# A change to a kernel

A Trainium2 kernel in raw Bass. Each change is traced through the code before it is run; then its result is given, and at the end why.

## The inputs

From the reference program:

~~~python
D_MODEL = 2048
BATCH = 1
SEQ = 256
DEPTH = 1
DEC_BATCH = 8
DEC_SEQ = 4
PAST_LEN = 2048
PAGE_SIZE = 128
D_MIX = D_MODEL
D_RG = D_MIX // 2
D_SC = D_MIX - D_RG
RG_HEADS = 16
RG_HEAD_DIM = D_RG // RG_HEADS
RG_CONV_W = 4
RG_C = 8.0
SC_GROUPS = 16
SC_CONV_W = 3
D_IN = 2 * D_RG + 3 * D_SC
N_MEM = 256
XA_HEADS = 4
XA_HEAD_DIM = D_MODEL // XA_HEADS
N_GROUPS = 4
EXPERTS_PER_GROUP = 4
N_EXPERTS = N_GROUPS * EXPERTS_PER_GROUP
TOP_K = 2
D_FF = D_MODEL // 4
EPS = 1e-6
kernel_name = "hymba_rglru_shortconv_memxattn_hmoe_step"
~~~

The reference program's inputs, by name, type and shape:

~~~text
x_prompt: float32 [1, 256, 2048]
x_sample: float32 [8, 4, 2048]
state_rglru_h: float32 [1, 8, 1024]
state_rglru_conv: float32 [1, 8, 3, 1024]
state_sconv: float32 [1, 8, 2, 1024]
cache_mem_k: float32 [1, 8, 256, 4, 512]
cache_mem_v: float32 [1, 8, 256, 4, 512]
mem_prompt: float32 [1, 256, 2048]
norm_mix: float32 [1, 2048]
w_in: float32 [1, 2048, 5120]
rg_conv_w: float32 [1, 4, 1024]
rg_conv_b: float32 [1, 1024]
rg_w_a: float32 [1, 16, 64, 64]
rg_b_a: float32 [1, 1024]
rg_w_x: float32 [1, 16, 64, 64]
rg_b_x: float32 [1, 1024]
rg_lambda: float32 [1, 1024]
sc_conv_w: float32 [1, 3, 1024]
norm_rg_out: float32 [1, 1024]
norm_sc_out: float32 [1, 1024]
w_out: float32 [1, 2048, 2048]
norm_xattn: float32 [1, 2048]
norm_mem: float32 [1, 2048]
xa_w_q: float32 [1, 2048, 2048]
xa_w_k: float32 [1, 2048, 2048]
xa_w_v: float32 [1, 2048, 2048]
xa_w_o: float32 [1, 2048, 2048]
norm_moe: float32 [1, 2048]
router_group_w: float32 [1, 2048, 4]
router_group_b: float32 [1, 4]
router_expert_w: float32 [1, 2048, 16]
router_expert_b: float32 [1, 16]
expert_w_gate: float32 [1, 16, 2048, 512]
expert_w_up: float32 [1, 16, 2048, 512]
expert_w_down: float32 [1, 16, 512, 2048]
norm_final: float32 [2048]
~~~

## The kernel

This version passes the check below. Parts that the changes do not touch are left out, as marked.

~~~python
import math
from contextlib import ExitStack
import numpy as np
import concourse.bass as bass
from concourse import mybir
ALU = mybir.AluOpType
ACT = mybir.ActivationFunctionType
AX = mybir.AxisListType
F32 = mybir.dt.float32
I32 = mybir.dt.int32
P = 128
D = 2048
DB = D // P
TP = 256
NB, ST = 8, 4
T = TP + NB * ST
RG = D // 2
GB = RG // P
CW, SW = 4, 3
NM = 256
NH = 4
HB = DB // NH
NG, EG = 4, 4
NE = NG * EG
TOP_K = 2
# ... lines 26 to 29 left out
XP = TP + NB * (CW - 1 + ST) + CW - 1
XO = XP - (CW - 1)
UP = TP + NB * (SW - 1 + ST) + SW - 1
UO = UP - (SW - 1)
SLOTS = 8
TW = 512
KT = 4
RAW = 4
TH = T // 2
C = 64
NJ = 2 * -(-((TOP_K * T + NE * (C - 1)) // C) // 2)
NOWHERE = 1000
ROWS, _r = {}, 0
for _n, _c in (("norm_mix", 2), ("norm_xattn", 2), ("norm_mem", 2), ("norm_moe", 2), ("rg_conv_w", CW),
               ("rg_conv_b", 1), ("rg_b_a", 1), ("rg_b_x", 1), ("rg_lambda", 1), ("sc_conv_w", SW),
               ("norm_rg_out", 1), ("norm_sc_out", 1), ("state_rglru_conv", NB * (CW - 1)),
               ("state_rglru_h", NB), ("state_sconv", NB * (SW - 1)), ("norm_final", 2)):
    ROWS[_n] = _r
    _r += _c
# ... lines 49 to 55 stand in the diff
               ("w_v", 16), ("w_o", 16), ("moe", 24)):
    TILE[_n] = _t
    _t += _c
UNIT, _u = {}, 0
# ... lines 60 to 73 stand in the diff
for _n, _c in (("w_in", 4), ("w_mid", 2), ("w_last", 4), ("w_out", 4), ("w_q", 4), ("w_o", 4)):
    GROUP[_n] = _g
    _g += _c
SUMS, _s = {}, 0
# ... lines 78 to 84 left out
PROMPT_KEYS, PROMPT_VALUES = [0, 1], 4 * NB + 2
class Count:
    def __init__(self, sem):
        self.sem, self.n, self.i, self.per = sem, 0, None, 0
# ... lines 89 to 104 left out
def build(nc, a, o):
    ctx = ExitStack()
    with ctx:
        def sb(name, shape, dt=F32):
            return ctx.enter_context(nc.sbuf_tensor(name, shape, dt))
        def sem(name):
            return ctx.enter_context(nc.semaphore(name))
        tiles = sb("tiles", [P, SLOTS * KT * TW + 1408])
# ... lines 113 to 117 left out
        hT = sb("hT", [P, DB, T])
# ... lines 119 to 121 left out
        ident = sb("ident", [P, P])
        mean_d = sb("mean_d", [P, 32])
        mean_g = sb("mean_g", [P, 32])
        ones = sb("ones", [P, P])
        rstd = sb("rstd", [P, 2, T])
        small = sb("small", [P, 8, GB])
        consts = sb("consts", [P, 8])
# ... lines 129 to 131 left out
        expert_of = sb("expert_of", [1, NJ], I32)
        seq_select = sb("seq_select", [P, NH * NB])
        seq_mask = sb("seq_mask", [P, NB])
        loops = sb("loops", [1, 1], I32)
        A = sb("A", [P, 17088])
        def cut(at, *shape):
            n = math.prod(shape)
            v = A[:, at:at + n]
            if len(shape) == 2:
                v = v.rearrange("p (a b) -> p a b", b=shape[1])
            if len(shape) == 3:
                v = v.rearrange("p (a b c) -> p a b c", b=shape[1], c=shape[2])
            return v, at + n
        x_nat, at = cut(0, 3, D)
        pack, _ = cut(10240, RG)
        mem_nat, _ = cut(12072, 2, D)
        rgx, at = cut(0, GB, XP)
        gelu, at = cut(at, GB, T)
        scb, at = cut(at, GB, T)
        usc, at = cut(at, GB, UP)
        xc, at = cut(at, GB, XO)
        HG = GB // 2
        gr, at = cut(at, HG, XO)
        gi, at = cut(at, HG, XO)
        ge, at = cut(at, HG, XO)
        gE, at = cut(at, HG, XO)
        mem_sums, _ = cut(13864, 3 * 8, P)
        sq_mix, _ = cut(GB * XP, DB, T)
        h_sums_out, _ = cut(DB * T, 3 * 8, TH)
        uc, _ = cut(0, GB, UO)
        wbd = kv_stage[:, :, :, :].rearrange("p a b c -> p (a b c)").rearrange("p (a b c) -> p a b c", a=2, b=GB)
        sq_res, _ = cut(DB * T, DB, T)
        qT = hT
        h_res, at = cut(0, DB, T)
        oT = h_res
        kT, at = cut(at, DB, NM)
        h_sums_q, _ = cut(13864 - 3 * 8 * TH, 3 * 8, TH)
        pr_prompt, at = cut(at, 2 * NH, NM)
        pT_prompt, at = cut(at, 2, NH * TP)
        pr, at = cut(at, NM)
        pT, at = cut(at, 2, P)
        st_prompt, at = cut(at, 4, 2 * NH)
        st, at = cut(at, 8)
        o_nat, at = cut(at, TW)
        assert at <= 13864
        A_all, A = A, mT[:, :, :].rearrange("p a b -> p (a b)")
        lg, at = cut(0, 3, NG + NE)
        gt, at = cut(at, 3, 20 * 4)
        same_logit, at = cut(at, NG + NE)
        gate16, at = cut(at, 3, NE)
        mask16, at = cut(at, 3, NE)
        posm, at = cut(at, 3, NE)
        w4, at = cut(at, 4)
        tab, at = cut(at, 6, NE)
        cmp, at = cut(at, NX, NE)
        jt, at = cut(at, 5, NX)
        job_first, at = cut(at, NJ)
        shifted, at = cut(at, 2, 4)
# ... lines 190 to 214 stand in the diff
        value_pair_sums = h_flat[:, 4096:4608].rearrange("p (j n) -> p j n", j=2)
        value_both_sums = pair_sums[:, :, :].rearrange("p j n -> p (j n)")[:, 0:TW].rearrange("p (j n) -> p j n", j=2)
        rstd_flat = rstd[:, :, :].rearrange("p a n -> p (a n)")
        diag = rstd_flat[:, 0:3 * P].rearrange("p (c n) -> p c n", c=3)
# ... lines 219 to 228 stand in the diff
        ps = ctx.enter_context(nc.psum_tensor("ps", [P, 8, 512], F32))
        ring_loaded = [sem(f"ring_loaded{s}") for s in range(SLOTS)]
        tile_used = sem("tile_used")
        unit_done = sem("unit_done")
        half_free = [sem("half0_free"), sem("half1_free")]
        x_loaded = [sem(f"x_loaded{c}") for c in range(3)]
        mem_loaded, pack_loaded, wbd_loaded, wr_loaded = map(
            sem, ("mem_loaded", "pack_loaded", "wbd_loaded", "wr_loaded"))
        squared, mean_root, diag_ready, mem_diag_ready = map(sem, ("squared", "mean_root", "diag_ready", "mem_diag_ready"))
        first_queries_ready = sem("first_queries_ready")
        xattn_root, logits_in, stat_out, token_root, token_rstd_ready = map(
            sem, ("xattn_root", "logits_in", "stat_out", "token_root", "token_rstd_ready"))
        consts_set, wbd_zeroed, wr_zeroed = map(sem, ("consts_set", "wbd_zeroed", "wr_zeroed"))
        partial_ready = sem("partial_ready")
        dve_step, pool_step = sem("dve_step"), sem("pool_step")
# ... lines 244 to 246 left out
        combined, memory_combined, mem_summed = sem("combined"), sem("memory_combined"), sem("mem_summed")
        root_ready = sem("root_ready")
        xc_ready, pads_ready = sem("xc_ready"), sem("pads_ready")
        lam_in, lam_exp = sem("lam_in"), sem("lam_exp")
        clamp_ready, exp_ready, mult_in_ready, mult_ready, scanned = map(
            sem, ("clamp_ready", "exp_ready", "mult_in_ready", "mult_ready", "scanned"))
        kv_stored = [sem("kv_stored0"), sem("kv_stored1")]
        states_ready, states_stored = sem("states_ready"), sem("states_stored")
        max_ready, probs_scaled = sem("max_ready"), sem("probs_scaled")
        cache_loaded = [sem(f"cache_loaded{n}") for n in range(CACHE_SLOTS)]
        turned, low_turn_out, high_turn_out = sem("turned"), sem("low_turn_out"), sem("high_turn_out")
        scored, scores_out, probs_turned, probs_out = map(sem, ("scored", "scores_out", "probs_turned", "probs_out"))
        weighted, weighted_out, headed, o_turned = map(sem, ("weighted", "weighted_out", "headed", "o_turned"))
        gate_in, gate_exp, mask_ready, jobs_ready = map(sem, ("gate_in", "gate_exp", "mask_ready", "jobs_ready"))
# ... lines 261 to 267 stand in the diff
            return gt[:, :, 4 * n:4 * n + w]
        def gates_unit(h, n):
            return UNIT[("gates", "gates_b")[h]] + n
        def gain(name, b):
            return vec[:, b % GB, ROWS[name] + b // GB:ROWS[name] + b // GB + 1]
        def plus(n, i, per):
            return n if i is None else n + i * per
        def start_unit(pe, u, i=None, per=0):
            if u >= 2:
                pe.wait_ge(half_free[u % 2], plus(2 * (u // 2), i, per))
        def read_out(eng, u, i=None, per=0):
            eng.wait_ge(half_free[u % 2], plus(2 * (u // 2) + 2, i, per))
        def after_event(eng, e, i=None, per=0):
            eng.wait_ge(unit_done, plus(e + 1, i, per))
        def after_tile(eng, t, i=None, per=0):
            eng.wait_ge(tile_used, plus(t + 1, i, per))
        def bank(u, b):
            return ps[:, 4 * (u % 2) + b, :]
        def half(u, n=T, banks=4):
            return ps[:, 4 * (u % 2):4 * (u % 2) + banks, 0:n]
        def from_banks(u, n=P):
            return ps[:, 4 * (u % 2):4 * (u % 2) + 4, :].rearrange("p b (k n) -> p b k n", k=4)[:, :, :, 0:n]
        def quads(x):
            return x.rearrange("p (b k) n -> p b k n", k=4)
        def wait_tile(pe, t, i=None, per=8):
            pe.wait_ge(ring_loaded[t % SLOTS], plus(16 * (t // SLOTS + 1), i, 16 * per // SLOTS))
        def tile_of(t):
            slot = t % 2 if TILE["w_v"] <= t < TILE["w_o"] else t % RAW
            return ring[:, slot, :].rearrange("p (k n) -> p k n", k=KT)
        def summed(name, j):
            slot = j % 2 if name in ("w_q", "w_v") else j % RAW
# ... lines 299 to 313 left out
        def attention_bank(b, n=1):
            first = 4 * ((UNIT["values"] + 1) % 2) + b
            return ps[:, first, :] if n == 1 else ps[:, first:first + n, :]
        def heads_banks(h):
            first = (4 * ((UNIT["heads"] + 1) % 2), 4 * (UNIT["heads"] % 2))[h in (1, 2)] + 2 * (h == 2)
# ... lines 319 to 327 left out
            return attention_bank(2 - 2 * c, 2)
        def one(u, x, n):
            return ps[:, 4 * (u % 2) + x // 512, x % 512:x % 512 + n]
        def group_unit(name, g, mp):
# ... lines 332 to 341 stand in the diff
            return w.rearrange("(g k p) m -> g p k m", k=KT, p=P)
        w_in, w_out, w_q, w_k, w_v, w_o = (tiles_of(a[n][0]) for n in (
            "w_in", "w_out", "xa_w_q", "xa_w_k", "xa_w_v", "xa_w_o"))
        e_gate = a["expert_w_gate"][0].rearrange("e (p g k) f -> e g p k f", k=KT, p=P)
        e_up = a["expert_w_up"][0].rearrange("e (p g k) f -> e g p k f", k=KT, p=P)
# ... lines 347 to 352 stand in the diff
            for c in range(2):
                sp.dma_start(x_nat[:, c, :], a["x_prompt"][0, c * P:(c + 1) * P, :]).then_inc(x_loaded[c], 16)
            sp.dma_start(x_nat[0:NB * ST, 2, :], a["x_sample"].rearrange("b t d -> (b t) d")).then_inc(x_loaded[2], 16)
            def load_mem_and_gates():
                sp.dma_start(mem_nat[:, :, :], a["mem_prompt"][0].rearrange("(c p) d -> p c d", p=P)).then_inc(mem_loaded, 16)
                sp.wait_ge(wbd_zeroed, 1)
                for n, weights in enumerate(("rg_w_a", "rg_w_x")):
                    for e in range(2):
                        src = a[weights][0].rearrange("(b two) i j -> two i b j", two=2)[e]
                        sp.dma_start(wbd[64 * e:64 * e + 64, n, :, 64 * e:64 * e + 64], src).then_inc(wbd_loaded, 16)
# ... lines 363 to 431 left out
            for half_sem in kv_stored:
                sp.wait_ge(half_sem, 16 * 3)
            cache_load(PROMPT_VALUES, mem_out[1][:, :, 0:2 * TW])
            sp.wait_ge(wr_zeroed, 1)
            sp.dma_start(wr[:, :, 0:NG], a["router_group_w"][0].rearrange("(b p) g -> p b g", p=P)).then_inc(wr_loaded, 16)
            sp.dma_start(wr[:, :, NG:NG + NE], a["router_expert_w"][0].rearrange("(b p) g -> p b g", p=P)).then_inc(wr_loaded, 16)
            sp.dma_start(rbias[:, 0:NG], a["router_group_b"][0].partition_broadcast(P)).then_inc(wr_loaded, 16)
            sp.dma_start(rbias[:, NG:], a["router_expert_b"][0].partition_broadcast(P)).then_inc(wr_loaded, 16)
            t = TILE["w_o"]
            load_matrix("w_o", w_o, 2, [(tile_used, t - 1), (tile_used, t), (weighted, NB), (headed, 2)]
# ... lines 442 to 448 stand in the diff
                        for half_sem in kv_stored:
# ... lines 450 to 456 stand in the diff
                    moe_load(m + j, src, i)
            def down_tiles(experts, m, i=None):
# ... lines 459 to 477 stand in the diff
                if c < 2:
                    sp.dma_start(o["y_prompt"][0, c * P:(c + 1) * P, :], y_nat[:, c, :]).then_inc(y_stored, 16)
                else:
                    sp.dma_start(o["y_sample"].rearrange("b t d -> (b t) d"), y_nat[0:NB * ST, 2, :]
                                 ).then_inc(y_stored, 16)
            sp.wait_ge(y_stored, 16 * 3)
        @block.gpsimd
        def _(pool):
            nc.gpsimd.memset(ident[:, :], 0.0).then_inc(pool_step, 1)
            pool.wait_ge(pool_step, 1)
            nc.gpsimd.affine_select(out=ident[:, :], in_=ident[:, :], compare_op=ALU.not_equal, fill=1.0, base=0,
                                    pattern=[[-1, P]], channel_multiplier=1).then_inc(consts_set, 1)
            nc.gpsimd.memset(mean_d[:, :], 1.0 / (32 * D)).then_inc(consts_set, 1)
# ... lines 491 to 496 left out
            nc.gpsimd.affine_select(out=seq_select[:, :], in_=ones[:, 0:NH * NB], compare_op=ALU.is_gt, fill=0.0, base=1,
                                    pattern=[[-ST, NH * NB]], channel_multiplier=1).then_inc(consts_set, 1)
            pool.wait_ge(consts_set, 7)
            nc.gpsimd.affine_select(out=seq_select[:, :], in_=seq_select[:, :], compare_op=ALU.is_gt, fill=0.0, base=ST,
                                    pattern=[[ST, NH * NB]], channel_multiplier=-1).then_inc(consts_set, 1)
# ... lines 502 to 543 left out
            pool.wait_ge(tile_used, TILE["w_o"])
            nc.gpsimd.memset(wr[:, :, :], 0.0).then_inc(wr_zeroed, 1)
            nc.gpsimd.affine_select(out=before[:, :], in_=ones[:, :], compare_op=ALU.is_gt, fill=0.0, base=0,
                                    pattern=[[1, P]], channel_multiplier=-1).then_inc(consts_set, 1)
            nc.gpsimd.iota(place_iota[:, :, :], pattern=[[0, 2], [1, C]], base=0, channel_multiplier=0,
                           allow_small_or_imprecise_dtypes=True).then_inc(consts_set, 1)
            pool.wait_ge(consts_set, 10)
            nc.gpsimd.tensor_copy(before_rep[0:NB * ST, :].rearrange("p (r t) -> p r t", r=4),
# ... lines 552 to 558 stand in the diff
            def turn(u, src_of, rows, blocks=DB):
                start_unit(pe, u)
                for b in range(blocks):
                    t = nc.tensor.transpose(bank(u, b // 4)[:, b % 4 * P:b % 4 * P + rows], src_of(b),
                                            ident[0:rows, 0:rows])
                t.then_inc(unit_done, 1)
            pe.wait_ge(consts_set, 6)
            pe.wait_ge(pack_loaded, 16 * 16)
            turn(UNIT["pack"], lambda b: pack[0:NROWS, b * P:(b + 1) * P], NROWS, GB)
            def turn_x(u, c):
                rows = P if c < 2 else NB * ST
# ... lines 570 to 578 left out
            for c in range(3):
                rows = P if c < 2 else NB * ST
# ... lines 581 to 830 left out
            def route(g):
                pe.wait_ge(h_ready, 4 * HREADY["moe"] + g + 1)
                for k in range(4 * g, 4 * g + 4):
                    c = 32 * (k % 4)
                    mm(bank(u, 0)[c:c + 32, 0:T], wr[:, k, :], hT[:, k, :], start=(k < 4), stop=(k >= DB - 4))
                pe.wait_ge(squares_ready, 5 + g + 1)
                for k in range(4 * g, 4 * g + 4):
# ... lines 838 to 849 stand in the diff
            start_unit(pe, UNIT["h_tok"])
            turn_tokens(0, range(12))
            route(3).then_inc(unit_done, 1)
            turn_tokens(0, range(12, 16)).then_inc(unit_done, 1)
            pe.wait_ge(logits_in, 1)
            pe.wait_ge(stat_out, 1)
            for c in range(3):
                own = rstd[:, 0, c * P:(c + 1) * P] if c < 2 else rstd[:, 1, 0:P]
                mm(bank(u, 2)[:, 32 * c:32 * c + NG + NE], own, same_logit[:, :], start=True, stop=True)
                m = mm(bank(u, 2)[:, 32 * c + 20:32 * c + 21], stat_sum[:, c * P:(c + 1) * P], ones[:, 0:1], start=True, stop=True)
# ... lines 860 to 897 stand in the diff
                        b = KT * g + k
                        for n in range(2):
                            m = mm(ps[C * n:C * n + C, BRANCH_BANK, :], xe[:, b, C * s:C * s + C],
                                   moe_tile(t + 2 * g + n).rearrange("p (k n) -> p k n", k=KT)[:, k, :],
                                   start=(b == 0), stop=(b == DB - 1))
                    m.then_inc(tile_used, 2)
# ... lines 904 to 910 left out
            def turn_act():
# ... lines 912 to 914 left out
                m.then_inc(unit_done, 1)
            def scatter_bank(q):
                return 4 * ((q + 1) % 2)
            def pair(i, last):
# ... lines 919 to 934 stand in the diff
                    for s in range(2):
                        wait_moe_tile(pe, 16 + 2 * k + s, i)
                    for b in range(4):
                        for s in range(2):
# ... lines 939 to 974 stand in the diff
                rows = P if c < 2 else NB * ST
                u = UNIT["y"] + c
                start_unit(pe, u)
                for b in range(DB):
# ... lines 979 to 982 left out
                m.then_inc(unit_done, 1)
        @block.scalar
        def _(act):
            fn, copy = nc.scalar.activation, nc.scalar.copy
            for name, rows in (("norm_mix", 2), ("norm_xattn", 2), ("norm_mem", 2), ("norm_moe", 2), ("rg_conv_w", CW),
# ... lines 988 to 990 left out
                src = a[name]
                if name == "norm_final":
                    src = src.rearrange("(r c) -> r c", c=RG)
                elif name.startswith("norm") and rows == 2:
                    src = src[0].rearrange("(r c) -> r c", c=RG)
                elif name in ("state_rglru_conv", "state_sconv"):
                    src = src[0].rearrange("b r c -> (b r) c")
                elif len(src.shape) == 3:
                    src = src[0]
# ... lines 1000 to 1002 left out
            for c in range(3):
                rows = P if c < 2 else NB * ST
# ... lines 1005 to 1138 left out
            for s in range(NB):
                act.wait_ge(max_ready, 3 + s)
                fn(pr[:, :], attention_bank(2)[:, 0:NM], ACT.Exp, bias=st[:, 1:2], scale=SCALE,
                   accum_out=st[:, 2:3]).then_inc(scores_out, 1)
                if s < NB - 1:
                    keys_out(8 * (s + 2), range(6))
                    if s % 2 == 0:
# ... lines 1146 to 1185 stand in the diff
            def pair(i, last):
                e = EVENT["moe"]
                after_event(act, e, i, PE_EVENTS)
# ... lines 1189 to 1209 stand in the diff
                rows = P if c < 2 else NB * ST
                u = UNIT["y"] + c
                after_event(act, EVENT["y"] + c, n_loops, PE_EVENTS)
                copy(y_nat[0:rows, c, 0:2 * TW].rearrange("p (a b) -> p a b", a=2), half(u, TW, 2)[0:rows]
                     ).then_inc(half_free[u % 2], 1)
        @block.vector
        def _(dve):
            step = Count(dve_step)
            v = nc.vector
            tt, ts, stt = v.tensor_tensor, v.tensor_scalar, v.scalar_tensor_tensor
            def then(ins):
                step.tick(ins)
                dve.wait_ge(dve_step, step.value())
# ... lines 1223 to 1226 left out
            def make_diag(c):
                rows = P if c < 2 else NB * ST
# ... lines 1229 to 1619 left out
            then(tt(G(18, 1), G(18, 1), G(17, 1), ALU.mult))
            then(tt(G(14), G(14), over(G(18, 1), 4), ALU.mult))
            then(tt(G(11), G(11), G(14), ALU.add))
            for c in range(3):
# ... lines 1624 to 1637 stand in the diff
            then(ts(extra, counts, float(C), None, ALU.is_gt))
# ... lines 1639 to 1645 stand in the diff
            ts(loops[0:1, 0:1], jt[0:1, 3, 0:1], float(NE // 2 - 1), None, ALU.add).then_inc(jobs_ready, 1)
            over_e = ends.unsqueeze(1).broadcast_to([P, NX, NE])
            then(tt(cmp[:, :, :], over_e, iota_g.unsqueeze(2).broadcast_to([P, NX, NE]), ALU.is_le))
            then(v.tensor_reduce(jt[:, 0, :], cmp[:, :, :], AX.X, ALU.add))
# ... lines 1650 to 1654 left out
            then(ts(jt[:, 0, :], jt[:, 0, :], float(NE - 1), None, ALU.min))
            v.tensor_copy(expert_of[0:1, 0:NE], place_iota[0:1, 0, 0:NE])
            v.tensor_copy(expert_of[0:1, NE:NJ], jt[0:1, 0, :]).then_inc(jobs_ready, 1)
            dve.wait_ge(jobs_ready, 2)
# ... lines 1659 to 1672 stand in the diff
                        m = ts(pick[:, c, C * s:C * s + C], place_iota[:, 0, :], shifted[:, s, c:c + 1], None, ALU.is_equal)
# ... lines 1674 to 1682 stand in the diff
            def product(t, n, i):
                after_tile(dve, TILE["moe"] + t + 7, i, 24)
                dve.wait_ge(silu_ready, plus(n, i, 2))
                tt(act_nat[0:C, :], silu[0:C, :], ps[C:2 * C, 5, :], ALU.mult).then_inc(product_out, 1)
            def pair(i, last):
                e = EVENT["moe"]
                turned_act(0, e, i)
# ... lines 1690 to 1702 stand in the diff
                    first = 4 * ((q + 1) % 2)
                    x = xT[:, 4 * q:4 * q + 4, :]
# ... lines 1705 to 1712 stand in the diff
                pair(i, False)
            step.leave_dynamic(n_loops)
            pair(n_loops, True)
            partial("final_stat", 3, 1, i=n_loops)
            apply_norm("norm_final", UNIT["final_stat"], xT, hT, range(DB), rstd[:, 0, :], T, h_ready, n_loops)
            for c in range(3):
                rows = P if c < 2 else NB * ST
                u = UNIT["y"] + c
                after_event(dve, EVENT["y"] + c, n_loops, PE_EVENTS)
                v.tensor_copy(y_nat[0:rows, c, 2 * TW:D].rearrange("p (a b) -> p a b", a=2),
                              ps[0:rows, 4 * (u % 2) + 2:4 * (u % 2) + 4, :]).then_inc(half_free[u % 2], 1)
# ... lines 1724 to 1748 left out
~~~

## The check

Each version is built for the chip and then run in the instruction-level simulator with its race detector on. The run must end, and the outputs must be finite and agree with the reference within bounds. A version can fail by a data race, a semaphore race, a deadlock, NaN or inf, wrong values, a read of memory that it has not written, or a refusal by the build. The simulator fills memory that was never written with NaN and refuses most reads of bytes that still belong to an earlier tile.

## Change 1, to the kernel above

~~~diff
--- before.py
+++ after.py
@@ -49,7 +49,8 @@
 NROWS = _r
 S_CONV, S_H, S_SC = 0, (1 + NB) * (CW - 1), (1 + NB) * CW
 NSTATE = S_SC + (1 + NB) * (SW - 1)
-PE_EVENTS, MOE_SLOTS = 7, 12
+PE_EVENTS, MOE_SLOTS = 7, 14
+HC = C // 2
 NX = NJ - NE
 TILE, _t = {}, 0
 for _n, _c in (("w_in", 16), ("w_mid", 8), ("w_last", 16), ("w_k", 16), ("w_out", 16), ("w_q", 16),
@@ -60,14 +61,14 @@
 for _n, _c in (("pack", 1), ("x", 1), ("h", 3), ("x_rest", 2), ("w_in", 8), ("mem", 2), ("gates", 2),
                ("w_mid", 4), ("gates_b", 2), ("w_last", 8),
                ("w_k", 3), ("mix_stat", 1), ("w_k_last", 1), ("states", 1), ("w_out", 8), ("w_q", 8),
-               ("values", 8), ("heads", 2), ("w_o", 8), ("router", 1), ("h_tok", 3),
+               ("values", 8), ("heads", 2), ("w_o", 8), ("router", 1), ("h_tok", 3), ("h_moe", 2),
                ("places", 1), ("final_stat", 1), ("y", 3)):
     UNIT[_n] = _u
     _u += _c
 EVENT, _e = {}, 0
 for _n, _c in (("pack", 1), ("x", 1), ("h", 3), ("x_rest", 2), ("mem", 2), ("gates", 4), ("mix_stat", 2),
                ("states", 1), ("xattn_stat", 2), ("router", 1), ("h_tok", 1), ("logits", 1), ("h_tok_rest", 2),
-               ("places", 1), ("pick_0", 1), ("moe", 6), ("final_stat", 2), ("y", 3)):
+               ("h_moe", 3), ("places", 1), ("counts", 1), ("pick_0", 1), ("moe", 6), ("final_stat", 2), ("y", 3)):
     EVENT[_n] = _e
     _e += _c
 GROUP, _g = {}, 0
@@ -190,25 +191,27 @@
         job_gate, at = cut(at, 3, 2)
         place_gate, at = cut(at, 2)
         h_rstd, at = cut(at, 4)
+        h_sam, _ = cut(at, D)
         silu, at = cut(at, TW)
         act_nat, at = cut(at, TW)
         actT, at = cut(at, 2, KT, C)
         assert at <= DB * NM
         h_sums_o, _ = cut(0, 3 * 8, TH)
         A = A_all
-        h_tok, at = cut(0, 2, D)
-        h_sam, at = cut(at, TW)
+        h_moe_or_zero, at = cut(0, DB, 1 + T)
+        h_moe = h_moe_or_zero[:, :, 1:1 + T]
+        h_tok, _ = cut(at, 2, D)
+        xe, at = cut(at, DB, 2 * C)
+        y_pair, at = cut(at, D)
         pick, at = cut(at, 3, 2 * C)
         spread, at = cut(at, T)
-        xe, at = cut(at, DB, 2 * C)
-        y_pair, at = cut(at, D)
         more_slots, at = cut(at, 3, KT * TW)
         wr, at = cut(at, DB, 32)
         before, at = cut(at, P)
         before_rep, at = cut(at, P)
         place_iota, at = cut(at, 2, C)
+        token_no, at = cut(at, 4)
         assert at <= 17088
-        h_rep = xe
         h_flat = h_res[:, :, :].rearrange("p b n -> p (b n)")
         cache_slots = [tiles[:, 11264:13312], tiles[:, 13312:15360], h_flat[:, 0:2048], h_flat[:, 2048:4096],
                        tiles[:, 15360:17408], ring[:, 2, :], ring[:, 3, :]]
@@ -219,10 +222,12 @@
         mean_sq, token_rstd = rstd_flat[:, 400:408], rstd_flat[:, 408:416]
         spare = mT[:, :, :].rearrange("p a b -> p (a b)")[:, 0:D]
         stat_sum = pair_sums[:, :, :].rearrange("p j n -> p (j n)")
+        slot_token = tiles[0:1, SLOTS * KT * TW:SLOTS * KT * TW + 4 * C].bitcast(I32)
         y_nat = ring[:, 0:3, :]
         moe_slots = [ring[:, 7, :]] + [more_slots[:, n, :] for n in range(3)]
         moe_slots.append(kv_stage[:, :, :, :].rearrange("p a b c -> p (a b c)"))
         moe_slots += [ring[:, n, :] for n in (0, 1, 4, 2, 5, 3, 6)]
+        moe_slots += [hT[:, :, :].rearrange("p b n -> p (b n)")[:, n * KT * TW:(n + 1) * KT * TW] for n in range(2)]
         halves = lambda x: x.rearrange("p (j k) n -> p j k n", j=3)
         mem_sums, h_sums_out, h_sums_q, h_sums_o = map(halves, (mem_sums, h_sums_out, h_sums_q, h_sums_o))
         states_nat = kv_stage[:, :, :, :].rearrange("p a b c -> p (a b c)")[:, 0:RG]
@@ -261,7 +266,9 @@
         pick_ready, silu_ready = sem("pick_ready"), sem("silu_ready")
         y_stored = sem("y_stored")
         moe_loaded = [sem(f"moe_loaded{n}") for n in range(MOE_SLOTS)]
-        h_rep_ready = sem("h_rep_ready")
+        tokens_numbered, slots_out = sem("tokens_numbered"), sem("slots_out")
+        xe_ready, xe_second_half = sem("xe_ready"), sem("xe_second_half")
+        h_tok_out, h_moe_out, root_loaded = sem("h_tok_out"), sem("h_moe_out"), sem("root_loaded")
         place_out, act_out, product_out, low_banks_out, high_banks_out = map(
             sem, ("place_out", "act_out", "product_out", "low_banks_out", "high_banks_out"))
         def G(n, w=4):
@@ -332,10 +339,17 @@
             return UNIT[name] + 2 * g + mp
         def after_combined(eng, name, g, mp):
             eng.wait_ge(combined, 2 * (GROUP[name] + g) + mp + 1)
+        def moe_slot(m):
+            m %= 24
+            return m if m in (12, 13) else m % 12
+        def moe_lag(m):
+            return 24 if m % 12 < 2 else 12
         def moe_tile(m):
-            return moe_slots[m % MOE_SLOTS]
+            return moe_slots[moe_slot(m)]
         def wait_moe_tile(pe, m, i=None):
-            pe.wait_ge(moe_loaded[m % MOE_SLOTS], plus(16 * (m // MOE_SLOTS + 1), i, 32))
+            pe.wait_ge(moe_loaded[moe_slot(m)], plus(16 * (m // moe_lag(m) + 1), i, 16 * 24 // moe_lag(m)))
+        slot_sums = ps[0:1, 7, 3 * P:3 * P + 2 * C]
+        first_slot_sums = ps[0:1, 4 * ((UNIT["places"] + 1) % 2) + 3, 0:2 * C]
         def sample_cols(x, lead, per):
             return x.rearrange("p (b t) -> p b t", t=lead + ST)[:, :, lead + ST - per:]
         def tiles_of(w):
@@ -347,6 +361,13 @@
         e_down = a["expert_w_down"][0].rearrange("e (k p) m -> e p k m", p=P)
         cache = [a[n][0].rearrange("b (c p) h d -> b c p (h d)", p=P) for n in ("cache_mem_k", "cache_mem_v")]
         mem_out = [o[n][0].rearrange("b (c p) h d -> p (b c) (h d)", p=P) for n in ("p_mem_k", "p_mem_v")]
+        def slot_row(p, first, n):
+            return slot_token[0:1, bass.ds(p % 2 * (2 * C) + first, n)]
+        def tokens_of_slots(engine, p, first, n):
+            _, tokens = nc.values_load_multi_w_load_instructions(
+                slot_row(p, first, n), engines=[engine], min_val=0, max_val=T,
+                skip_runtime_bounds_check_because="a slot's sum over the tokens holds at most one token's number, 1 to T")
+            return tokens
         block = ctx.enter_context(nc.Block())
         @block.sync
         def _(sp):
@@ -442,7 +463,9 @@
                         + [(tile_used, t + n + 1) for n in range(RAW)])
             def moe_load(m, src, i=None):
                 if m >= MOE_SLOTS:
-                    sp.wait_ge(tile_used, plus(TILE["moe"] + m - MOE_SLOTS + 1, i, 24))
+                    sp.wait_ge(tile_used, plus(TILE["moe"] + m - moe_lag(m) + 1, i, 24))
+                elif m >= 12:
+                    after_event(sp, EVENT["h_tok_rest"] + 1)
                 elif m < 5:
                     sp.wait_ge(tile_used, TILE["w_o"] + 1)
                     if m == 4:
@@ -450,7 +473,7 @@
                             sp.wait_ge(half_sem, 16 * 4)
                 else:
                     sp.wait_ge(tile_used, TILE["moe"] - RAW + 1 + (0, 1, 1, 2, 2, 3, 3)[m - 5])
-                sp.dma_start(moe_tile(m), src).then_inc(moe_loaded[m % MOE_SLOTS], 16)
+                sp.dma_start(moe_tile(m), src).then_inc(moe_loaded[moe_slot(m)], 16)
             def branch_tiles(e, m, tiles, i=None):
                 for j in tiles:
                     src = (e_gate, e_up)[j % 2][bass.ds(e, 1), j // 2].rearrange("o p k f -> (o p) (k f)")
@@ -459,19 +482,19 @@
                 for j in range(8):
                     moe_load(m + j, e_down[bass.ds(experts[j % 2], 1), :, j // 2].rearrange("o p m -> (o p) m"), i)
             branch_tiles(0, 0, range(8))
-            branch_tiles(1, 8, range(4))
+            branch_tiles(1, 8, range(MOE_SLOTS - 8))
             sp.wait_ge(jobs_ready, 2)
             def expert(g):
                 return sp.value_load(expert_of[0:1, bass.ds(g, 1)], min_val=0, max_val=NE - 1)
             n_loops = sp.value_load(loops[0:1, 0:1], min_val=NE // 2 - 1, max_val=NJ // 2 - 1)
             with sp.Fori(0, n_loops) as i:
                 experts = [expert(i * 2 + n) for n in range(4)]
-                branch_tiles(experts[1], 8, range(4, 8), i)
+                branch_tiles(experts[1], 8, range(MOE_SLOTS - 8, 8), i)
                 down_tiles([experts[0], expert(i * 2 + 1)], 16, i)
                 branch_tiles(experts[2], 24, range(8), i)
-                branch_tiles(experts[3], 32, range(4), i)
+                branch_tiles(experts[3], 32, range(MOE_SLOTS - 8), i)
             experts = [expert(n_loops * 2 + n) for n in range(2)]
-            branch_tiles(experts[1], 8, range(4, 8), n_loops)
+            branch_tiles(experts[1], 8, range(MOE_SLOTS - 8, 8), n_loops)
             down_tiles([experts[0], expert(n_loops * 2 + 1)], 16, n_loops)
             for c in range(3):
                 read_out(sp, UNIT["y"] + c)
@@ -552,7 +575,30 @@
                                   before[0:NB * ST, 0:NB * ST].unsqueeze(1).broadcast_to([NB * ST, 4, NB * ST])
                                   ).then_inc(consts_set, 1)
             pool.wait_ge(weighted, NB - 1)
+            nc.gpsimd.iota(token_no[:, 0:3], pattern=[[P, 3]], base=1, channel_multiplier=1,
+                           allow_small_or_imprecise_dtypes=True).then_inc(tokens_numbered, 1)
             sum_matrix("w_o", 2)
+            pool.wait_ge(tile_used, TILE["moe"])
+            nc.gpsimd.memset(h_moe_or_zero[:, :, 0:1], 0.0).then_inc(tokens_numbered, 1)
+            def gather(p, s, slots):
+                for first in range(0, slots, 16):
+                    at = C * s + first
+                    for n, token in enumerate(tokens_of_slots(mybir.EngineType.Pool, p, at, 16)):
+                        m = nc.gpsimd.tensor_copy(xe[:, :, at + n:at + n + 1], h_moe_or_zero[:, :, bass.ds(token, 1)])
+                m.then_inc(xe_ready, 1)
+            pool.wait_ge(tokens_numbered, 2)
+            pool.wait_ge(h_moe_out, 3)
+            pool.wait_ge(slots_out, 1)
+            for s in range(2):
+                gather(0, s, HC)
+            pool.wait_ge(jobs_ready, 2)
+            n_loops = pool.value_load(loops[0:1, 0:1], min_val=NE // 2 - 1, max_val=NJ // 2 - 1)
+            with pool.Fori(0, n_loops) as i:
+                pool.wait_ge(slots_out, plus(2, i, 1))
+                after_tile(pool, TILE["moe"] + 7, i, 24)
+                gather(i + 1, 0, C)
+                after_tile(pool, TILE["moe"] + 15, i, 24)
+                gather(i + 1, 1, C)
         @block.tensor
         def _(pe):
             mm = nc.tensor.matmul
@@ -838,12 +884,20 @@
                     c = 32 * (k % 4)
                     m = mm(bank(u, 1)[c:c + 32, 0:T], mean_d[:, :], sq_res[:, k, :], start=(k < 4), stop=(k >= DB - 4))
                 return m
+            own_rows = (P, P, NB * ST)
             def turn_tokens(c, blocks):
                 uc = UNIT["h_tok"] + c
                 for b in blocks:
-                    own = hT[:, b, c * P:(c + 1) * P] if c < 2 else h_rep[:, b, :]
-                    m = nc.tensor.transpose(bank(uc, b // 4)[:, b % 4 * P:(b % 4 + 1) * P], own, ident[:, :])
+                    m = nc.tensor.transpose(bank(uc, b // 4)[0:own_rows[c], b % 4 * P:(b % 4 + 1) * P],
+                                            hT[:, b, c * P:c * P + own_rows[c]], ident[:, :])
                 return m
+            def turn_back(c, out):
+                rows = own_rows[c]
+                pe.wait_ge(h_tok_out, c + 1)
+                for b in range(DB):
+                    m = nc.tensor.transpose(out(b), (h_tok[:, c, :] if c < 2 else h_sam[0:rows, :])[:, b * P:(b + 1) * P],
+                                            ident[0:rows, 0:rows])
+                m.then_inc(unit_done, 1)
             start_unit(pe, u)
             for g in range(3):
                 route(g)
@@ -860,38 +914,33 @@
             m.then_inc(unit_done, 1)
             for c in range(1, 3):
                 start_unit(pe, UNIT["h_tok"] + c)
-                if c == 2:
-                    pe.wait_ge(h_rep_ready, 1)
                 turn_tokens(c, range(DB)).then_inc(unit_done, 1)
+            for c in range(2):
+                start_unit(pe, UNIT["h_moe"] + c)
+                turn_back(c, lambda b: bank(UNIT["h_moe"] + c, b // 4)[:, b % 4 * P:(b % 4 + 1) * P])
             u = UNIT["places"]
             start_unit(pe, u)
+            turn_back(2, lambda b: bank(u, 0)[:, b * NB * ST:(b + 1) * NB * ST])
             pe.wait_ge(consts_set, 11)
             pe.wait_ge(mask_ready, 1)
-            own_rows = (P, P, NB * ST)
             for c in range(3):
                 for k in range(c + 1):
                     n = own_rows[k]
                     earlier = ones[0:n, :] if k < c else before[:, :] if c < 2 else before_rep[0:n, :]
-                    mm(bank(u, c)[:, 0:NE], earlier, mask16[0:n, k, :], start=(k == 0), stop=(k == c))
+                    m = mm(bank(u, 1 + c)[:, 0:NE], earlier, mask16[0:n, k, :], start=(k == 0), stop=(k == c))
+            m.then_inc(unit_done, 1)
             for k in range(3):
                 n = own_rows[k]
-                m = mm(bank(u, 3)[:, 0:NE], ones[0:n, :], mask16[0:n, k, :], start=(k == 0), stop=(k == 2))
+                m = mm(bank(u, 3)[:, P:P + NE], ones[0:n, :], mask16[0:n, k, :], start=(k == 0), stop=(k == 2))
             m.then_inc(unit_done, 1)
-            def gather(blocks):
-                for b in blocks:
-                    for c in range(2):
-                        mm(ps[:, b // 4, b % 4 * P:(b % 4 + 1) * P], h_tok[:, c, b * P:(b + 1) * P], pick[:, c, :],
-                           start=(b % 4 == 0 and c == 0), stop=False, skip_group_check=True)
-            def gather_samples():
-                for j in range(4):
-                    for r in range(4):
-                        own = slice(32 * r, 32 * r + NB * ST)
-                        m = mm(ps[:, r, j * P:(j + 1) * P], h_sam[own, j * P:(j + 1) * P], pick[own, 2, :],
-                               start=False, stop=True, skip_group_check=True)
+            def number_slots(out):
+                for c in range(3):
+                    n = own_rows[c]
+                    m = mm(out, token_no[0:n, c:c + 1], pick[0:n, c, :], start=(c == 0), stop=(c == 2))
                 m.then_inc(unit_done, 1)
             ACT_BANK, BRANCH_BANK, GATE_BANK, SPREAD_BANK = 4, 5, 6, 7
-            def branch(s, t, i):
-                for g in range(4):
+            def branch(s, t, i, groups=range(4)):
+                for g in groups:
                     wait_moe_tile(pe, t + 2 * g, i)
                     wait_moe_tile(pe, t + 2 * g + 1, i)
                     for k in range(KT):
@@ -919,16 +968,17 @@
                 place()
                 pe.wait_ge(product_out, plus(1, i, 2))
                 turn_act()
-                branch(1, 8, i)
+                pe.wait_ge(xe_ready, plus(2, i, 2))
+                branch(1, 8, i, range(1))
                 if not last:
                     pe.wait_ge(pick_ready, plus(2, i, 1))
-                    pe.wait_ge(low_banks_out, plus(2, i, 4))
-                    gather(range(0, 6))
+                    number_slots(slot_sums)
+                branch(1, 8, i, range(1, 4))
                 pe.wait_ge(product_out, plus(2, i, 2))
                 pe.wait_ge(act_out, plus(1, i, 2))
                 turn_act()
                 if not last:
-                    gather(range(6, 10))
+                    pe.wait_ge(slots_out, plus(2, i, 1))
                 pe.wait_ge(act_out, plus(2, i, 2))
                 pe.wait_ge(place_out, plus(1, i, 1))
                 for k in range(KT):
@@ -939,36 +989,37 @@
                             m = mm(ps[C * s:C * s + C, 4 + b, :], actT[:, s, k, :],
                                    moe_tile(16 + 2 * k + s)[:, b * TW:(b + 1) * TW], start=(k == 0), stop=(k == KT - 1))
                     m.then_inc(tile_used, 2)
-                if not last:
-                    gather(range(10, DB))
-                    gather_samples()
                 for q in range(4):
                     if q % 2 == 0:
                         pe.wait_ge(high_banks_out, plus(2 + q // 2, i, 4))
-                    else:
-                        pe.wait_ge(low_banks_out, plus((2 if last else 4) + q // 2, i, 4))
+                    elif q == 3:
+                        pe.wait_ge(low_banks_out, plus(1, i, 2))
                     for b in range(4):
                         j = 4 * q + b
                         m = mm(ps[:, scatter_bank(q) + b, 0:T], y_pair[:, j * P:(j + 1) * P], spread[:, :],
                                start=True, stop=True)
                     m.then_inc(unit_done, 1)
                 if not last:
+                    pe.wait_ge(low_banks_out, plus(2, i, 2))
                     pe.wait_ge(high_banks_out, plus(4, i, 4))
+                    pe.wait_ge(xe_ready, plus(3, i, 2))
                     branch(0, 24, i)
-            for c in range(3):
-                read_out(pe, UNIT["h_tok"] + c)
+            read_out(pe, UNIT["h_moe"] + 1)
+            pe.wait_ge(tokens_numbered, 1)
+            pe.wait_ge(pick_ready, 1)
+            number_slots(first_slot_sums)
             read_out(pe, UNIT["places"])
+            pe.wait_ge(slots_out, 1)
+            pe.wait_ge(xe_ready, 1)
+            pe.wait_ge(xe_second_half, 1)
+            branch(0, 0, None)
+            pe.wait_ge(xe_second_half, 2)
             pe.wait_ge(jobs_ready, 2)
             n_loops = pe.value_load(loops[0:1, 0:1], min_val=NE // 2 - 1, max_val=NJ // 2 - 1)
-            pe.wait_ge(pick_ready, 1)
-            gather(range(DB))
-            gather_samples()
-            pe.wait_ge(low_banks_out, 2)
-            branch(0, 0, None)
             with pe.Fori(0, n_loops) as i:
                 pair(i, False)
             pair(n_loops, True)
-            pe.wait_ge(low_banks_out, plus(4, n_loops, 4))
+            pe.wait_ge(low_banks_out, plus(2, n_loops, 2))
             pe.wait_ge(high_banks_out, plus(4, n_loops, 4))
             stat("final_stat", [(mean_d, hT, range(DB), T)], squares_ready, (9, 3, 0))
             for c in range(3):
@@ -1146,40 +1197,59 @@
                         store_memory(1, s // 2)
                     keys_out(8 * (s + 2), range(6, 8))
             squares(UNIT["w_o"], sq_res)
+            fn(job_gate[:, 0, 0:1], consts[:, 0:1], ACT.Sqrt).then_inc(root_loaded, 1)
             u = UNIT["router"]
             after_event(act, EVENT["router"])
             copy(stat_sum[:, 0:TP], bank(u, 1)[:, 0:TP])
             copy(stat_sum[:, TP:TP + P].rearrange("p (r t) -> p r t", r=4),
                  bank(u, 1)[:, TP:T].unsqueeze(1).broadcast_to([P, 4, NB * ST])).then_inc(stat_out, 1)
-            copy(h_rep[:, :, :].rearrange("p b (r t) -> p b r t", r=4),
-                 hT[:, :, TP:T].unsqueeze(2).broadcast_to([P, DB, 4, NB * ST])).then_inc(h_rep_ready, 1)
             after_event(act, EVENT["logits"])
             fn(h_rstd[:, 0:3], bank(u, 2)[:, 0:96].rearrange("p (c n) -> p c n", n=32)[:, :, 20], ACT.Sqrt,
                bias=consts[:, 0:1]).then_inc(token_root, 1)
+            def tokens_out(c):
+                u = UNIT["h_tok"] + c
+                rows = P if c < 2 else NB * ST
+                after_event(act, EVENT["h_tok_rest"] + c - 1 if c else EVENT["h_tok"])
+                h = ps[0:rows, 4 * (u % 2):4 * (u % 2) + 4, :].rearrange("p a b -> p (a b)").rearrange("p (q b) -> p b q", b=DB)
+                dst = h_tok[:, c, :] if c < 2 else h_sam[0:rows, :]
+                fn(dst.rearrange("p (b q) -> p b q", b=DB), h, ACT.Copy, scale=h_rstd[0:rows, c:c + 1]
+                   ).then_inc(half_free[u % 2], 2)
+                read_out(act, u)
+                act.sem_inc(h_tok_out, 1)
+            def turned_back(c):
+                u = UNIT["h_moe"] + c
+                after_event(act, EVENT["h_moe"] + c)
+                if c < 2:
+                    copy(quads(h_moe[:, :, c * P:(c + 1) * P]), from_banks(u)).then_inc(half_free[u % 2], 2)
+                    read_out(act, u)
+                    act.sem_inc(h_moe_out, 1)
+                else:
+                    copy(h_moe[:, :, TP:T], bank(u, 0).rearrange("p (b n) -> p b n", b=DB)).then_inc(h_moe_out, 1)
+            act.wait_ge(token_rstd_ready, 1)
+            tokens_out(0)
             act.wait_ge(gate_in, 1)
             fn(G(4), G(3), ACT.Exp).then_inc(gate_exp, 1)
+            tokens_out(1)
             act.wait_ge(gate_in, 2)
             fn(G(17, 1), G(16, 1), ACT.Exp).then_inc(gate_exp, 1)
-            act.wait_ge(token_rstd_ready, 1)
+            tokens_out(2)
             for c in range(3):
-                u = UNIT["h_tok"] + c
-                after_event(act, EVENT["h_tok_rest"] + c - 1 if c else EVENT["h_tok"])
-                h = ps[:, 4 * (u % 2):4 * (u % 2) + 4, :].rearrange("p a b -> p (a b)").rearrange("p (q b) -> p b q", b=DB)
-                if c < 2:
-                    m = fn(h_tok[:, c, :].rearrange("p (b q) -> p b q", b=DB), h, ACT.Copy, scale=h_rstd[:, c:c + 1])
-                else:
-                    for r in range(4):
-                        own = slice(32 * r, 32 * r + NB * ST)
-                        m = fn(h_sam[own, :].rearrange("p (b q) -> p b q", b=4), h[own, 4 * r:4 * r + 4, :], ACT.Copy,
-                               scale=h_rstd[own, 2:3])
-                m.then_inc(half_free[u % 2], 2)
-            act.wait_ge(jobs_ready, 2)
-            n_loops = act.value_load(loops[0:1, 0:1], min_val=NE // 2 - 1, max_val=NJ // 2 - 1)
+                turned_back(c)
+            def slots_numbered(sums, e, i, p):
+                after_event(act, e, i, PE_EVENTS)
+                copy(slot_row(p, 0, 2 * C), sums).then_inc(slots_out, 1)
+            slots_numbered(first_slot_sums, EVENT["pick_0"], None, 0)
+            act.wait_ge(slots_out, 1)
+            act.wait_ge(h_moe_out, 3)
+            act.wait_ge(tokens_numbered, 2)
+            for s in range(2):
+                for first in range(HC, C, 16):
+                    at = C * s + first
+                    for n, token in enumerate(tokens_of_slots(mybir.EngineType.Activation, 0, at, 16)):
+                        m = copy(xe[:, :, at + n:at + n + 1], h_moe_or_zero[:, :, bass.ds(token, 1)])
+                m.then_inc(xe_second_half, 1)
             def lower(dst, first):
                 return dst.rearrange("p (a b) -> p a b", a=4)[:, 0:2, :], ps[:, first:first + 2, :]
-            def picked(e, i):
-                after_event(act, e, i, PE_EVENTS)
-                copy(*lower(xe[:, :, :].rearrange("p b c -> p (b c)"), 0)).then_inc(low_banks_out, 1)
             def gate_branch(t, i):
                 after_tile(act, TILE["moe"] + t + 7, i, 24)
                 fn(silu[0:C, :], ps[0:C, 5, :], ACT.Silu).then_inc(silu_ready, 1)
@@ -1189,21 +1259,26 @@
                 for s in range(2):
                     copy(place_gate[C * s:C * s + C, 0:1], ps[C * s:C * s + C, 6, s:s + 1])
                 copy(spread[:, :], ps[:, 7, 0:T]).then_inc(place_out, 1)
+                if not last:
+                    slots_numbered(slot_sums, e + 1, i, i + 1)
                 gate_branch(8, i)
                 after_tile(act, TILE["moe"] + 16 + 7, i, 24)
                 act.wait_ge(place_out, plus(1, i, 1))
                 dst, src = lower(y_pair, 4)
                 fn(dst, src, ACT.Copy, scale=place_gate[:, 0:1]).then_inc(high_banks_out, 1)
                 if not last:
-                    picked(e + 2, i)
                     gate_branch(24, i)
-            picked(EVENT["pick_0"], None)
             gate_branch(0, None)
+            act.wait_ge(jobs_ready, 2)
+            n_loops = act.value_load(loops[0:1, 0:1], min_val=NE // 2 - 1, max_val=NJ // 2 - 1)
             with act.Fori(0, n_loops) as i:
                 pair(i, False)
             pair(n_loops, True)
             for g in range(4):
-                act.wait_ge((high_banks_out, low_banks_out)[g % 2], plus(3 + g // 2, n_loops, 4))
+                if g % 2 == 0:
+                    act.wait_ge(high_banks_out, plus(3 + g // 2, n_loops, 4))
+                else:
+                    act.wait_ge(low_banks_out, plus(1 + g // 2, n_loops, 2))
                 fn(hT[:, 4 * g:4 * g + 4, :], xT[:, 4 * g:4 * g + 4, :], ACT.Square).then_inc(squares_ready, 1)
             root("final_stat", rstd[:, 0, :], bank(UNIT["final_stat"], 2)[:, 0:T], n_loops)
             for c in range(3):
@@ -1624,14 +1699,22 @@
                 m = tt(gate16[:, c, :].rearrange("p (g j) -> p g j", g=NG), G(1)[:, c].unsqueeze(2).broadcast_to([P, NG, EG]),
                        G(11)[:, c].unsqueeze(1).broadcast_to([P, NG, EG]), ALU.mult)
             then(m)
+            dve.wait_ge(consts_set, 10)
             u = UNIT["places"]
             after_event(dve, EVENT["places"])
             for c in range(3):
-                m = stt(out=posm[:, c, :], in0=bank(u, c)[:, 0:NE], scalar=4.0 * NOWHERE, in1=mask16[:, c, :],
+                m = stt(out=posm[:, c, :], in0=bank(u, 1 + c)[:, 0:NE], scalar=4.0 * NOWHERE, in1=mask16[:, c, :],
                         op0=ALU.add, op1=ALU.mult)
             then(m)
-            v.tensor_copy(tab[:, 0, :], bank(u, 3)[:, 0:NE]).then_inc(half_free[u % 2], 2)
-            ts(posm[:, :, :], posm[:, :, :], -4.0 * NOWHERE, None, ALU.add)
+            then(ts(posm[:, :, :], posm[:, :, :], -4.0 * NOWHERE, None, ALU.add))
+            dve.wait_ge(root_loaded, 1)
+            for g in range(2):
+                v.tensor_copy(job_gate[:, :, g:g + 1], gate16[:, :, g:g + 1])
+                for c in range(3):
+                    m = ts(pick[:, c, C * g:C * g + C], place_iota[:, 0, :], posm[:, c, g:g + 1], None, ALU.is_equal)
+            m.then_inc(pick_ready, 1)
+            after_event(dve, EVENT["counts"])
+            v.tensor_copy(tab[:, 0, :], bank(u, 3)[:, P:P + NE]).then_inc(half_free[u % 2], 2)
             read_out(dve, u)
             counts, extra, ends, onesr = (tab[:, n, :] for n in range(4))
             v.memset(onesr, 1.0)
@@ -1639,7 +1722,6 @@
             for n in range(2, -(-T // C)):
                 then(stt(out=extra, in0=counts, scalar=float(C * n), in1=extra, op0=ALU.is_gt, op1=ALU.add))
             then(v.tensor_tensor_scan(ends, onesr, extra, 0.0, ALU.mult, ALU.add))
-            dve.wait_ge(consts_set, 10)
             iota_g = place_iota[:, 0, 0:NX]
             then(ts(jt[:, 4, 0:NX // 2], iota_g[:, 0:NX // 2], 2.0, ends[:, NE - 1:NE], ALU.mult, ALU.is_lt))
             then(v.tensor_reduce(jt[:, 3, 0:1], jt[:, 4, 0:NX // 2], AX.X, ALU.add))
@@ -1659,14 +1741,10 @@
             n_loops = dve.value_load(loops[0:1, 0:1], min_val=NE // 2 - 1, max_val=NJ // 2 - 1)
             def make_picks(p):
                 for s in range(2):
-                    if isinstance(p, int) and p == 0 and s == 0:
-                        first = job_first[:, 0:1]
-                        cols = lambda x: x[:, :, 0:1]
-                    else:
-                        g = p * 2 + s
-                        e = dve.value_load(expert_of[0:1, bass.ds(g, 1)], min_val=0, max_val=NE - 1)
-                        first = job_first[:, bass.ds(g, 1)]
-                        cols = lambda x: x[:, :, bass.ds(e, 1)]
+                    g = p * 2 + s
+                    e = dve.value_load(expert_of[0:1, bass.ds(g, 1)], min_val=0, max_val=NE - 1)
+                    first = job_first[:, bass.ds(g, 1)]
+                    cols = lambda x: x[:, :, bass.ds(e, 1)]
                     v.tensor_copy(job_gate[:, :, s:s + 1], cols(gate16))
                     then(ts(shifted[:, s, 0:3], cols(posm).rearrange("p c o -> p (c o)"), first, None, ALU.subtract))
                     for c in range(3):
@@ -1674,9 +1752,6 @@
                 m.then_inc(pick_ready, 1)
             def upper(dst, first):
                 return dst.rearrange("p (a b) -> p a b", a=4)[:, 2:4, :], ps[:, first + 2:first + 4, :]
-            def picked(e, i):
-                after_event(dve, e, i, PE_EVENTS)
-                v.tensor_copy(*upper(xe[:, :, :].rearrange("p b c -> p (b c)"), 0)).then_inc(low_banks_out, 1)
             def turned_act(s, e, i):
                 after_event(dve, e, i, PE_EVENTS)
                 v.tensor_copy(actT[:, s, :, :].rearrange("p k c -> p (k c)"), ps[:, 4, 0:KT * C]).then_inc(act_out, 1)
@@ -1690,13 +1765,11 @@
                 if not last:
                     make_picks(i + 1)
                 product(8, 2, i)
-                turned_act(1, e + 1, i)
+                turned_act(1, e + (1 if last else 2), i)
                 after_tile(dve, TILE["moe"] + 16 + 7, i, 24)
                 dve.wait_ge(place_out, plus(1, i, 1))
                 dst, src = upper(y_pair, 4)
                 ts(dst, src, place_gate[:, 0:1], None, ALU.mult).then_inc(high_banks_out, 1)
-                if not last:
-                    picked(e + 2, i)
                 eS = e + (2 if last else 3)
                 for q in range(4):
                     after_event(dve, eS + q, i, PE_EVENTS)
@@ -1705,8 +1778,6 @@
                     tt(x, x, ps[:, first:first + 4, 0:T], ALU.add).then_inc((high_banks_out, low_banks_out)[q % 2], 1)
                 if not last:
                     product(24, 3, i)
-            make_picks(0)
-            picked(EVENT["pick_0"], None)
             product(0, 1, None)
             with dve.Fori(0, n_loops) as i:
                 step.enter(i, 2)
~~~

### Trace

1. Hunks in order.
- Constants: `MOE_SLOTS` becomes 14 and `HC` is 32. Units `h_moe` (2) and events `h_moe` (3) and `counts` (1) are added.
- Layout: `h_sam` moves to mT, `h_moe_or_zero` is new, `h_tok` lies over `xe`/`y_pair`, and `token_no` and `slot_token` are new. Weight slots 12 and 13 lie in `hT`.
- Semaphores: `tokens_numbered`, `slots_out`, `xe_ready`, `xe_second_half`, `h_tok_out`, `h_moe_out`, `root_loaded`.
- Helpers and SP: `moe_slot`, `moe_lag`, two slot-sum views, token register loads and new load ranges.
- Pool: numbering, zero column, dynamic-column gather.
- PE: 32-row sample transpose, `turn_back`, split places/counts, `number_slots`, no gather matmuls.
- ACT: tokens out, turned back, slot numbers, half of the first gather.
- DVE: early picks, counts read later, `picked` removed.

2. Sizes. NJ = 24, NX = 8.
- In A: h_moe 0..4624, h_tok 4624..8720, xe 4624..6672, y_pair ..8720, pick ..9104, spread ..9392, more_slots ..15536, wr ..16048, before ..16176, before_rep ..16304, place_iota ..16432, token_no ..16436. The limit is 17088.
- In mT the cuts reach 776 at `h_rstd`. `h_sam` is 776..2824 of 4096. The assert does not cover its end, but it fits.

3. Does `h_tok` destroy `sq_res` (4608..9216)? `tokens_out(0)` waits for EVENT h_tok, which PE posts after `route(3)`, the last reader of `sq_res`. The zero column touches 0, 289, ..., 4335, below 4608, and waits for `tile_used` >= TILE["moe"], when the w_o matmuls over `oT` are done. Both are ordered.

4. Weight ring.
- m=0,1 use slots 0,1; m=12,13 use slots 12,13; m=14 uses slot 2; m=24 uses slot 0; m=36 uses slot 12.
- Waits for i=0: m=12 gives 16, m=14 gives 32, m=24 gives 16*(1+1)=32, m=26 gives 48. Slot 0 gains 16 a trip and slot 2 gains 32, as `16 * 24 // moe_lag(m)` says.
- Refill of m=36 waits for tile 12 used, of m=14 for tile 2.
- First loads into `hT` wait for `h_tok_rest` + 1, the last transpose out of `hT`. The final squares into `hT` come after the first scatter of the last pair, past branch(1, 8).

5. Units. `router` is 73, `h_tok` 74..76, `h_moe` 77, 78, `places` 79, `final_stat` 80. Unit 79 waits half 1 >= 78, met by `turned_back(0)`. Unit 80 waits half 0 >= 80, met by 40 units of 2. ACT runs tokens_out(0), gate 1, tokens_out(1), gate 2, tokens_out(2), turned_back. PE's `turn_back(0)` needs only `h_tok_out` 1 and unit 77's half. No cycle appears.

6. Events per trip: first turn e, slot numbers e+1, second turn e+2, four scatters e+3..e+6, so 7. In the last pair the second turn is e+1 and the scatters start at e+2, as DVE's `eS` has it.

7. Are the gather semaphores consistent? Pool gives `xe_ready` 1, 2 before the loop and ACT gives `xe_second_half` 1, 2. PE waits for both halves before each branch. In trip 0 gather(1, 0) waits for tile 7, gather(1, 1) for tile 15, and PE waits `xe_ready` 3 before branch(0, 24). In trip 5 the waits are 12 and 13. Row parity p % 2 of `slot_token` is rewritten two numbers later, after PE's `xe_ready` wait of the trip between. Ordered.

8. Values. `token_no` at (p, c) is 128c + p + 1, and for c=2 only 32 rows enter. An empty slot sums to 0 and picks the zero column. The permutation of h_tok ("(q b)" to "(b q)") survives the transpose, so block b holds features 16q+b, matching `(p g k)`. Experts 0 and 1 take ranks 0..63 of `posm`, taking `job_first` as 0 there; the lines that compute it are left out.

9. Low banks. `low_banks_out` now rises by 2 a trip. Scatter q=1 in trip 0 writes banks 0..3 after `slots_out` 1 and `read_out(pe, UNIT["h_moe"] + 1)`. q=3 waits 1+2i. The next trip is held by 2+2i. This closes.

10. PSUM at `places`. Unit 79 is odd, so its banks are 4..7. Sample columns go to bank 4 and read_out for ACT's read of it comes through `slots_out`. The three rank products go to `bank(u, 1 + c)`: banks 5, 6, 7. Then `m.then_inc(unit_done, 1)` fires EVENT places. PE goes straight on to `mm(bank(u, 3)[:, P:P + NE], ...)`, columns 128..143 of bank 7. No wait stands between.

11. What does DVE do then? `after_event(dve, EVENT["places"])`, then three `stt` reads; c=2 reads `bank(u, 3)[:, 0:NE]`, bank 7, columns 0..15, all 128 partitions. It may begin as soon as the places event lands. Could another line hold PE? `mask_ready` and `consts_set` 11 are waited for earlier, and the counts matmuls wait on nothing. Could another line hold DVE? Only `consts_set` 10 precedes the event; `after_event(dve, EVENT["counts"])` comes after the reads. So a PE write and a DVE read of bank 7, all quadrants, are unordered. The Trainium skill's PSUM page says such a pair collides even at disjoint columns, and asks for a guard by bank × quadrant, not by address. Before the change ranks and counts had four banks and one event, so this is new.

12. A similar place: `slot_sums` is bank 7, columns 384..511, partition 0. ACT's `copy(spread[:, :], ps[:, 7, 0:T])` reads that bank, and PE waits for `place_out` only later. `number_slots` is held by `pick_ready`; the DVE lines before `make_picks` are left out, so whether they wait for `place_out` is not visible.

13. Operands. GpSimd touches only SBUF. The int32 row is written from PSUM by ACT. The dummy Sqrt writes `job_gate`, and DVE waits for `root_loaded` before its own write. The other users of the tail of `tiles` at 16384..16640 are left out.

14. Weighing. Slots, units, events, gather and bytes close on printed lines. The unordered bank 7 pair of steps 10 and 11 is open on every schedule in terms of waits, though the columns are disjoint and the overlap in time is short, so a check by bytes alone would let it through. The check names bank conflicts among the races. The forecast is a data race at `places`.

Verdict before the run: it fails with a data race (chance of passing: 46 in 100).

### Result

The version failed with a data race.

~~~text
PsumBankConflict: PSUM bank conflict (core 0): DVE READ(ps) and the earlier PE WRITE(ps) both use PSUM bank 7, partitions 0-31, and nothing orders them: the earlier instruction is PE instruction #3829 and engine DVE is only synchronized with PE instructions through #3827.
Prior Instruction I-6874 :  PE Matmult out=[dt.float32@ps_set+3712:[[4096, 128], [1, 16]]] in=[dt.float32@mT_set+384:[[4096, 128], [1, 16]], dt.float32@ones_set:[[128, 128], [1, 128]]] start_tensor_calc=False stop_tensor_calc=False tile_size=(128, 128) tile_position=(0, 0) 
Current Instruction I-9739 : DVE TensorScalarPtr out=[dt.float32@mT_set+448:[[4096, 128], [1, 16]]] in=[dt.float32@ps_set+3584:[[4096, 128], [1, 16]], 4000, dt.float32@mT_set+400:[[4096, 128], [1, 16]]] op0=AluOpType.add reverse0=False op1=AluOpType.mult reverse1=False apply_transpose=False is_tensor_scalar_addr=False is_scalar_tensor_tensor=True is_tensor_tensor_scan=False negate_second_output=False  update:S[dve_step]++1
~~~

## Trying a fix

Steps 10 and 11 found it: PE #3829 is the k=1 count matmul (`ps_set+3712`, bank 7 column 128), I-9739 the c=2 `stt` (`ps_set+3584`, column 0); #3827 ends the ranks. DVE must wait for `counts`. Step 12's `slot_sums` lacks a `place_out` wait: `make_picks` has none.

~~~diff
--- before.py
+++ after.py
@@ -973,4 +973,5 @@
                 if not last:
                     pe.wait_ge(pick_ready, plus(2, i, 1))
+                    pe.wait_ge(place_out, plus(1, i, 1))
                     number_slots(slot_sums)
                 branch(1, 8, i, range(1, 4))
@@ -1702,5 +1703,5 @@
             dve.wait_ge(consts_set, 10)
             u = UNIT["places"]
-            after_event(dve, EVENT["places"])
+            after_event(dve, EVENT["counts"])
             for c in range(3):
                 m = stt(out=posm[:, c, :], in0=bank(u, 1 + c)[:, 0:NE], scalar=4.0 * NOWHERE, in1=mask16[:, c, :],
@@ -1714,5 +1715,4 @@
                     m = ts(pick[:, c, C * g:C * g + C], place_iota[:, 0, :], posm[:, c, g:g + 1], None, ALU.is_equal)
             m.then_inc(pick_ready, 1)
-            after_event(dve, EVENT["counts"])
             v.tensor_copy(tab[:, 0, :], bank(u, 3)[:, P:P + NE]).then_inc(half_free[u % 2], 2)
             read_out(dve, u)
~~~

The count matmuls wait on nothing more from DVE than the ranks do, so the later event adds no cycle and puts every PE write of bank 7 before DVE's reads. `place_out` of the trip comes from ACT after event e, which PE has already posted, so that wait closes too. No space or event count moves. The remaining risk is a later fault that this one hid, in the gathers, the tail of `tiles` or left-out lines. Chance of passing: 70 in 100.

The patched version passed the check.

The run confirms that DVE's wait for `counts` ends the conflict; no chip run was made. The patch over-orders: only the c=2 read shares bank 7, so c=0 and c=1 lose their overlap with the counts. "every PE write of bank 7" is false: `place()`, `number_slots(slot_sums)` and the scatters write it later. The `place_out` hunk was not tested alone; the code supports it.

## Why change 1 failed

The deciding rule is in the Trainium skill's PSUM page: two engines collide on a bank × quadrant even at disjoint columns. Before the change one event followed both ranks and counts, so DVE's wait covered every bank it read. By that page, a chip on which the two accesses overlap would raise `PSUM_COLLISION` and could return wrong ranks to DVE.

The trace in hindsight. The forecast was right, and steps 10 and 11 decided it. Step 12 is false where it says that the DVE lines before `make_picks` are left out. In `pair` the only line there is `turned_act(0, e, i)`, which waits for event e, and neither it nor `make_picks` waits for `place_out`. PE's printed lines from event e to `number_slots(slot_sums)` did not wait for it either, so by the printed code ACT's read of bank 7 and PE's write were unordered there too. The patched version adds that wait; the failing run stopped at the first fault and did not reach this one. Step 13 misses one printed view of the tail of `tiles`: `cache_slots` has `tiles[:, 15360:17408]`, which covers 16384..16640, though the lines that load and read that slot are mostly left out. Step 14 is false where it says that the check names bank conflicts: the printed check names data races, and the result shows that a bank conflict is counted as one.

To carry over. When one completion event is split in two so that a reader can start earlier, list each bank × quadrant that the producer still writes after the first event and check that the reader touches none of them before it waits for the second, whatever the columns.
